# A change to a kernel

A Trainium2 kernel in raw Bass. Each change is traced through the code before it is run; then its result is given, and at the end why.

## The inputs

From the reference program:

~~~python
D_MODEL = 1024
BATCH = 1
SEQ = 128
DEPTH = 2
DEC_BATCH = 1
DEC_SEQ = 256
PAST_LEN = 128
GRID_W = 64
D_CONV = 512
CONV_WIDTH = 31
N_HEADS_B = 4
HEAD_DIM_B = 64
D_ATTN = N_HEADS_B * 2 * HEAD_DIM_B
D_IN_EVEN = 2 * D_CONV + 3 * D_ATTN
D_MIX_OUT = D_CONV + D_ATTN
N_FOURIER_GROUPS = 4
N_EXPERT_GROUPS = 4
EXPERTS_PER_GROUP = 4
N_EXPERTS = N_EXPERT_GROUPS * EXPERTS_PER_GROUP
TOP_K_IN_GROUP = 2
D_EXPERT = 512
ROPE_BASE = 10000.0
Q_BLOCK = 128
N_ATTN_LAYERS = (DEPTH + 1) // 2
N_FOURIER_LAYERS = DEPTH // 2
EPS = 1e-6
kernel_name = 'hybrid_diffusion_conv_diffattn_fnet_hmoe_step'
~~~

The reference program's inputs, by name, type and shape:

~~~text
x_prompt: float32 [1, 128, 1024]
x_sample: float32 [1, 256, 1024]
cache_k: float32 [1, 1, 128, 4, 128]
cache_v: float32 [1, 1, 128, 4, 128]
c: float32 [1, 1024]
c_ctx: float32 [1024]
w_mod: float32 [2, 1024, 6144]
b_mod: float32 [2, 6144]
norm1_g: float32 [2, 1024]
norm2_g: float32 [2, 1024]
w_in_even: float32 [1, 1024, 2560]
conv_w: float32 [1, 31, 512]
conv_b: float32 [1, 512]
conv_ln_g: float32 [1, 512]
conv_ln_b: float32 [1, 512]
lambda_q1: float32 [1, 64]
lambda_k1: float32 [1, 64]
lambda_q2: float32 [1, 64]
lambda_k2: float32 [1, 64]
subln_g: float32 [1, 128]
w_out_even: float32 [1, 1024, 1024]
w_fnet: float32 [1, 1024, 1024]
w_router_group: float32 [2, 1024, 4]
b_router_group: float32 [2, 4]
w_router_expert: float32 [2, 1024, 16]
b_router_expert: float32 [2, 16]
w_gate_exp: float32 [2, 16, 1024, 512]
w_up_exp: float32 [2, 16, 1024, 512]
w_down_exp: float32 [2, 16, 512, 1024]
final_norm_g: float32 [1024]
~~~

## The kernel

This version passes the check below. Parts that the changes do not touch are left out, as marked.

~~~python
import numpy as np
import concourse.bass as bass
from concourse import mybir
from contextlib import ExitStack
D = 1024
TOK = 384
TB = 3
NE = 16
SLOTS = 2 * TOK
F = 512
UNIT = 2048
RAW, SPL = 6, 3
# ... lines 13 to 18 left out
BIG = 100000.0
CAP = 96
GROUPS = 3
# ... lines 22 to 42 left out
C_ID, C_TRI, C_ONE = 0, 128, 256
# ... lines 44 to 47 left out
C_HALF = 620
C_SC = 636
# ... lines 50 to 56 stand in the diff
    c = np.zeros((128, C_ALL), np.float32)
    p = np.arange(128)
# ... lines 59 to 64 left out
        for half, pos in enumerate((j // 64, j % 64)):
# ... lines 66 to 71 left out
    for b in range(4):
        c[:, C_EP + 17 * b:C_EP + 17 * b + 16] = (CAP * b + p)[:, None]
        c[:, C_EP + 17 * b + 16] = BIG
        c[:, C_P + b] = p + CAP * b
# ... lines 76 to 81 stand in the diff
        c[:, C_SEL + i] = p % 32 == i
# ... lines 83 to 98 left out
def build(nc, x_prompt, x_sample, cache_k, cache_v, c, c_ctx, w_mod, b_mod, norm1_g, norm2_g, w_in_even,
# ... lines 100 to 103 left out
    f32, f32r, i32 = mybir.dt.float32, mybir.dt.float32r, mybir.dt.int32
    ACT, ALU, AX = mybir.ActivationFunctionType, mybir.AluOpType, mybir.AxisListType
    ds = bass.ds
    ctx = ExitStack()
    with ctx:
        def sem(name):
            return ctx.enter_context(nc.semaphore(name))
        at = [16512]
        def place(name, words, dt=f32, shape=None, over=None):
            off = over if over is not None else at[0]
            if over is None:
                at[0] += -(-4 * words // 32) * 32
            return nc.alloc_sbuf_tensor_at(name, [128] + list(shape or [words]), dt, offset=off)
# ... lines 117 to 123 left out
        o_th, o_tl = at[0], at[0] + 12 * D
# ... lines 125 to 134 left out
        par = place("par", 6 * D, f32, [3, 2, D])
        mrt = place("mrt", 768, f32, [3, 256], over=o_par + 16 * D)
        bz = place("bz", 1024, f32, [4, 256], over=o_par + 20 * D)
# ... lines 138 to 143 left out
        o_s = at[0]
# ... lines 145 to 151 left out
        xg = place("xg", 1024, over=o_s)
        xg1 = place("xg1", 1024, over=o_h)
        sg = place("sg", 512, over=o_s + 4096)
        hid = place("hid", 512, over=o_s + 6144)
        yrow = place("yrow", 1024, over=o_s + 8192)
        yT = place("yT", 3 * D, f32, [8, TOK], over=o_s + 4096)
        lgT = place("lgT", TOK, over=o_s + 16896)
# ... lines 159 to 165 stand in the diff
        hTo = place("hTo", 512, f32, [4, 128], over=o_s + 16384)
        P = place("P", 3072, f32, [2, 2, 768], over=o_s)
        dftt = place("dftt", 2304, over=o_s + 12288)
        assert o_s + 12288 + 9216 <= end_s
        cst = place("cst", C_N)
# ... lines 171 to 188 left out
        lams = place("lams", 8)
        sub = place("sub", 128)
        wr = place("wr", 160, f32, [8, 20])
        brt = place("brt", 40, f32, [2, 20])
# ... lines 193 to 198 stand in the diff
        mxi = place("mxi", 8, i32)
        assert at[0] <= 229344, at[0]
        ps = ctx.enter_context(nc.psum_tensor("ps", [128, 8, 512], f32))
        ident = cst[:, C_ID:C_ID + 128]
        modd = nc.dram_tensor("modd", [4, 2, 3, D], f32).ap()
        def quads(t, row):
            return t[row::32, :]
        modx = nc.dram_tensor("modx", [3, 2, 3 * D], f32).ap()
# ... lines 207 to 218 stand in the diff
        s_hf, s_hfa, s_mh, s_ml = sem("first_h"), sem("first_h_act"), sem("first_hi"), sem("first_lo")
        s_gate, s_plain, s_pev = sem("gates_in"), sem("plain_used"), sem("plain_evac")
        s_mxs, s_mset, s_mdone = [sem(f"products_stored{i}") for i in range(2)], sem("set_in"), sem("set_done")
        s_sq, s_rstd, s_h = sem("sq_sum"), sem("rstd"), sem("h_ready")
# ... lines 223 to 233 stand in the diff
        s_yo, s_y = sem("proj_added"), sem("y_ready")
# ... lines 235 to 242 left out
        s_xsc, s_xtp, s_xT = sem("x_scattered"), sem("x_picked"), sem("x_T")
        s_xg = [sem(f"x_gathered{i}") for i in range(2)]
        s_sg, s_hid, s_hT = sem("silu_gate"), sem("hidden"), sem("hid_T")
# ... lines 246 to 251 stand in the diff
        s_dch, s_pch, s_ach = sem("dve_chain"), sem("pool_chain"), sem("act_chain")
        OV = [{n: sem(f"ov{l}_{n}") for n in ("g", "i", "u", "tp", "xt", "sg", "hid", "htp", "ht", "y", "st")}
# ... lines 254 to 257 left out
        hid_ps = ps[:, 2:5, 0:256].rearrange("p s (g n) -> p s g n", g=2)
# ... lines 259 to 264 stand in the diff
        block = ctx.enter_context(nc.Block())
        @block.sync
        def _(sp):
# ... lines 268 to 281 left out
            def load(r, src, k=None):
                if r >= RAW:
                    sp.wait_ge(*freed(r - RAW))
                dst = raw[:, r % RAW, :]
# ... lines 286 to 296 left out
            def overflow_loads(l):
                O = OV[l]
# ... lines 299 to 355 left out
        def hold(pool, signal, value):
            pool.wait_ge(signal, value)
            pool.sem_inc(s_hold, 1)
        def overflow_pool(pool, l):
            O = OV[l]
            pool.wait_ge(s_mx, l + 1)
            cnt = pool.value_load(mxi[0:1, 0:1], min_val=0, max_val=TOK)
            with pool.If(cnt > CAP):
                for b in (1, 2, 3):
                    with pool.Fori(0, NE) as e:
                        n0 = NE * (b - 1)
                        hold(pool, O["i"], e + (17 * (b - 1) + 1))
                        pool.indirect_dma_start(
                            out=xg[0:CAP, :], out_offset=None, in_=xs,
                            in_offset=bass.IndirectOffsetOnAxis(ap=gix[0:CAP, 0:1], axis=0),
                            bounds_check=SLOTS - 1, oob_is_err=False).then_inc(O["g"], 16)
# ... lines 372 to 379 stand in the diff
            def link(ins):
                n[0] += 1
                ins.then_inc(s_pch, 1)
                pool.wait_ge(s_pch, n[0])
# ... lines 384 to 391 stand in the diff
                for c in range(3):
                    pool.dma_start(quads(bz[:, c, :], i), b_mod[0, D * c:D * c + D].rearrange("(j n) -> j n", j=4)).then_inc(s_bmod, 16)
                pool.dma_start(quads(bz[:, 3, :], i), norm1_g[0].rearrange("(j n) -> j n", j=4)).then_inc(s_bmod, 16)
            nc.gpsimd.memset(zpad[:], 0.0).then_inc(s_zp, 1)
            def load_par(m):
                for cond in range(2):
                    pool.dma_start(par[:, 0:2, cond, :], modd[m, cond, 0:2, :].partition_broadcast(128)).then_inc(s_par, 16)
            def load_gate(m):
                pool.dma_start(par[:, 2, :, :], modd[m, :, 2, :].partition_broadcast(128)).then_inc(s_gate, 16)
# ... lines 401 to 420 left out
            for l in range(2):
# ... lines 422 to 424 left out
                if l == 0:
                    pool.wait_ge(s_plain, 7)
                    for i, v in enumerate((lambda_q1, lambda_k1, lambda_q2, lambda_k2)):
                        pool.dma_start(lamv[:, i, :], v[0].partition_broadcast(128)).then_inc(s_yin, 16)
                    pool.dma_start(lnb[:, 0, :], conv_ln_g[0].partition_broadcast(128)).then_inc(s_yin, 16)
                    pool.dma_start(lnb[:, 1, :], conv_ln_b[0].partition_broadcast(128)).then_inc(s_yin, 16)
                    pool.dma_start(sub[:], subln_g[0].partition_broadcast(128)).then_inc(s_yin, 16)
                    for m in range(2):
                        pool.dma_start(brt[:, m, 0:4], b_router_group[m].partition_broadcast(128)).then_inc(s_yin, 16)
                        pool.dma_start(brt[:, m, 4:20], b_router_expert[m].partition_broadcast(128)).then_inc(s_yin, 16)
# ... lines 435 to 440 stand in the diff
                            if tap > 1:
# ... lines 442 to 493 left out
                for t in range(TB):
                    for k in range(2):
                        pool.indirect_dma_start(
                            out=xs, out_offset=bass.IndirectOffsetOnAxis(ap=di[:, 3 * k + t:3 * k + t + 1], axis=0),
                            in_=h[:, t, :], in_offset=None, bounds_check=SLOTS - 1, oob_is_err=False).then_inc(s_xsc, 16)
                def gather(e):
                    for s in range(GROUPS):
                        pool.indirect_dma_start(
                            out=xg3[e % 2][:, s, :], out_offset=None, in_=xs4,
                            in_offset=bass.IndirectOffsetOnAxis(ap=stab[:, 16 * s + e:16 * s + e + 1], axis=0),
                            bounds_check=4 * SLOTS - 1, oob_is_err=False).then_inc(s_xg[e % 2], 16)
                def scatter(e):
                    pool.wait_ge(s_yev, NE * l + e + 1)
                    for s in range(GROUPS):
                        pool.indirect_dma_start(
                            out=ysl4, out_offset=bass.IndirectOffsetOnAxis(ap=stab[:, 16 * s + e:16 * s + e + 1], axis=0),
                            in_=yrow3[:, s, :], in_offset=None, bounds_check=4 * SLOTS - 1, oob_is_err=False).then_inc(s_ysc, 16)
                pool.wait_ge(s_zp, l + 2)
                pool.wait_ge(s_mx, l + 1)
                pool.wait_ge(s_xsc, 96 * (l + 1))
# ... lines 514 to 536 stand in the diff
                else:
                    pool.dma_start(par[:, 0, 0, :], final_norm_g.partition_broadcast(128)).then_inc(s_par, 16)
                if l == 0:
                    pool.wait_ge(s_gu, 1)
# ... lines 541 to 548 left out
        def _(pe):
            def mm(out, a, b, start, stop):
                return nc.tensor.matmul(out, a, b, start=start, stop=stop)
# ... lines 552 to 560 left out
            def plain(q, bank):
                r, kp = plain_ring(q), q % 4
                pe.wait_ge(s_raw[r % RAW], 16 * (r // RAW + 1))
                if q == 16:
                    pe.wait_ge(s_mrow, 3)
                if kp == 0 and q >= 20:
                    pe.wait_ge(s_pev, q // 4 - 4)
                w = raw[:, r % RAW, :].rearrange("p (k n) -> p k n", k=2)
                for k in range(2):
                    for j in range(4):
                        last = mm(ps[32 * j:32 * j + 32, bank, 0:256], cS[:, 2 * kp + k, :], w[:, k, 256 * j:256 * j + 256],
                                  kp + k == 0, kp + k == 4)
                last.then_inc(s_plain, 1)
# ... lines 574 to 583 left out
            def project(g0, l):
# ... lines 585 to 633 left out
                for t in range(TB):
                    last = mm(ps[:, 6, 20 * t:20 * t + 20], lgT[:, 128 * t:128 * t + 128], cst[:, C_SEL:C_SEL + 20], True, True)
                last.then_inc(s_lg, 1)
            pe.wait_ge(s_sil, 1)
            for q in range(4):
                plain(q, 6)
            pe.wait_ge(s_cst, 16)
# ... lines 641 to 651 stand in the diff
            for c in range(2):
# ... lines 653 to 657 left out
            for l in range(2):
                if l == 0:
# ... lines 660 to 687 left out
                    for q in range(8, 12):
                        plain(q, 7)
                    for i in range(4):
# ... lines 691 to 697 stand in the diff
                        if j == 3:
# ... lines 699 to 794 left out
                tri, one = cst[:, C_TRI:C_TRI + 128], cst[:, C_ONE:C_ONE + 128]
                sel = rt[:, 320:368]
# ... lines 797 to 799 left out
                def count(n, i, by):
                    return n if i is None else i * (2 * by) + n
# ... lines 802 to 834 left out
                def expert(e, i=None):
                    pe.wait_ge(s_xT, count(NE * l + e + 1, i, 1))
                    if e or l:
                        pe.wait_ge(s_hid, count(NE * l + e, i, 1))
                    into_hidden(e, 0, i)
                    into_hidden(e, 1, i)
                    if e:
                        pe.wait_ge(s_hT, count(NE * l + e, i, 1))
                        if e > 1 or l:
                            pe.wait_ge(s_yev, count(NE * l + e - 1, i, 1))
                        out_of_hidden(e - 1, 0, i)
                        out_of_hidden(e - 1, 1, i)
# ... lines 847 to 858 left out
                O = OV[l]
                pe.wait_ge(s_mx, l + 1)
                cnt = pe.value_load(mxi[0:1, 0:1], min_val=0, max_val=TOK)
                with pe.If(cnt > CAP):
                    for b in (1, 2, 3):
                        with pe.Fori(0, NE) as e:
# ... lines 865 to 871 left out
                            for u in range(6):
                                if u == 4:
                                    pe.wait_ge(O["hid"], e + (n0 + 1))
# ... lines 875 to 877 left out
                                    last.then_inc(O["htp"], 1)
                                    pe.wait_ge(O["ht"], e + (n0 + 1))
                                pe.wait_ge(O["w"][u % 2], e * 48 + 16 * (3 * n0 + u // 2 + 1))
                                if u < 4:
                                    w = wov[:, u % 2, :].rearrange("p (k n) -> p k n", k=4)
                                    for k in range(4):
                                        kk = 4 * (u % 2) + k
                                        last = mm(ps[0:CAP, 2 + u // 2, :], xTo[:, kk, 0:CAP], w[:, k, :], kk == 0, kk == 7)
                                else:
                                    w = wov[:, u % 2, :].rearrange("p (k n) -> p k n", k=2)
                                    for k in range(2):
                                        kk = 2 * (u - 4) + k
# ... lines 890 to 900 stand in the diff
            cnt = act.value_load(mxi[0:1, 0:1], min_val=0, max_val=TOK)
            with act.If(cnt > CAP):
                for b in (1, 2, 3):
                    with act.Fori(0, NE) as e:
                        n0 = NE * (b - 1)
                        act.wait_ge(O["tp"], e + (n0 + 1))
                        for j in range(2):
                            last = nc.scalar.activation(xTo[:, 4 * j:4 * j + 4, 0:CAP],
                                                        ps[:, j, :].rearrange("p (k n) -> p k n", k=4)[:, :, 0:CAP], ACT.Copy)
                        last.then_inc(O["xt"], 1)
                        act.wait_ge(O["u"], e * 6 + (6 * n0 + 4))
                        nc.scalar.activation(sg[0:CAP, :], ps[0:CAP, 2, :], ACT.Silu).then_inc(O["sg"], 1)
                        act.wait_ge(O["htp"], e + (n0 + 1))
                        nc.scalar.activation(hTo[:, :, 0:CAP], ps[:, 4, :].rearrange("p (k n) -> p k n", k=4)[:, :, 0:CAP],
# ... lines 915 to 921 stand in the diff
                n = 16 * (ring(g) // RAW + 1)
                act.wait_ge(s_raw[ring(g) % RAW], n if i is None else i * 16 + n)
                if WF <= g < WF + SPL:
                    act.wait_ge(s_dn, 2 * NE)
                elif g >= SPL:
                    act.wait_ge(s_unit, g - SPL + 1 if i is None else i * 6 + (g - SPL + 1))
                nc.scalar.activation(H[:, g % SPL, :], raw[:, ring(g) % RAW, :], ACT.Copy).then_inc(s_hi, 1)
            def squares(added=None):
                for t in range(TB):
                    if added is not None:
                        act.wait_ge(s_gu, added + t + 1)
                    nc.scalar.activation(h[:, t, :], y[:, t, :], ACT.Square, accum_out=small[:, t:t + 1]).then_inc(s_sq, 1)
            def t_hi(r):
                for t in range(TB):
                    act.wait_ge(s_tp, 3 * r + t + 1)
                    for b in range(2):
                        nc.scalar.activation(hTh[:, 4 * b:4 * b + 4, 128 * t:128 * t + 128],
                                             ps[:, 2 * t + b, :].rearrange("p (k n) -> p k n", k=4), ACT.Copy).then_inc(s_th, 1)
            def f_hi(q):
                act.wait_ge(s_s2, q + 1)
                for oc in range(2):
                    nc.scalar.activation(hTh[:, 2 * q + oc, :], ps[:, 4 + 2 * (q % 2) + oc, 0:TOK], ACT.Copy).then_inc(s_fh, 1)
            act.dma_start(cT[:, 0, :], c_ctx.rearrange("(p k) -> p k", p=128)).then_inc(s_cT, 16)
            act.dma_start(cT[:, 1, :], c[0].rearrange("(p k) -> p k", p=128)).then_inc(s_cT, 16)
            act.dma_start(cst[:], consts[:, 0:C_N]).then_inc(s_cst, 16)
# ... lines 947 to 950 left out
            act.wait_ge(s_cz, 1)
# ... lines 952 to 958 stand in the diff
                if ci >= 2:
                    act.wait_ge(s_mxs[ci % 2], 32 * (ci // 2))
                nc.scalar.activation(mrow2[:, ci % 2, :], ps[:, bank, 0:256], ACT.Copy).then_inc(s_pev, 1)
                act.wait_ge(s_pev, ci + 1)
                for cond in range(2):
                    act.dma_start(modx[ci // 3, cond, D * (ci % 3):D * (ci % 3) + D].rearrange("(j n) -> j n", j=4),
                                  quads(mrow2[:, ci % 2, :], cond)).then_inc(s_mxs[ci % 2], 16)
            def count(n, i, by):
                return n if i is None else i * (2 * by) + n
            for l in range(2):
# ... lines 969 to 978 left out
                if l == 0:
# ... lines 980 to 997 left out
                    def sigmoid_out(j, b):
# ... lines 999 to 1001 left out
                        nc.scalar.activation(sig[:], ps[:, b:b + 2, 0:TOK], ACT.Sigmoid).then_inc(s_sig, 1)
                    def qkv_out(j, b, dst):
                        act.wait_ge(s_unit, WIN + j + 1)
                        nc.scalar.activation(dst, ps[:, b:b + 3, 0:256], ACT.Copy).then_inc(s_qkv, 1)
                    def products(t0, t1):
                        for tap in range(t0, t1):
                            src = zpad[:, 0, tap:tap + CL]
                            if tap:
                                if tap > 2:
# ... lines 1011 to 1017 stand in the diff
                    sigmoid_out(0, 6)
# ... lines 1019 to 1034 left out
                    qkv_out(7, 4, h[:, :, 768:1024])
# ... lines 1036 to 1042 stand in the diff
                        act.wait_ge(s_atp, j + 1)
                        nc.scalar.activation(dst, ps[:, j, :].rearrange("p (k n) -> p k n", k=4), ACT.Copy,
# ... lines 1045 to 1055 left out
                    for u in range(12):
# ... lines 1057 to 1071 left out
                        dst = cat[:, t, 512 + 128 * hd:640 + 128 * hd]
# ... lines 1073 to 1088 left out
                        chunk_out(j)
# ... lines 1090 to 1097 stand in the diff
                        act.wait_ge(s_s1, q + 1)
                        for jj in range(2):
                            nc.scalar.activation(
                                P[:, q % 2, jj, :].rearrange("p (s n) -> p s n", s=2)[:, :, 128:384],
                                ps[:, 2 * jj + 1, :].rearrange("p (s n) -> p s n", s=2), ACT.Copy).then_inc(s_Pa, 1)
# ... lines 1103 to 1109 left out
                nc.scalar.activation(lgT[:], ps[:, 7, 0:TOK], ACT.Copy).then_inc(s_lgc, 1)
                act.wait_ge(s_rg, 2 * l + 1)
                nc.scalar.activation(rt[:, 72:84], rt[:, 60:72], ACT.Exp).then_inc(s_re, 1)
                act.wait_ge(s_rg, 2 * l + 2)
                nc.scalar.activation(rt[:, 303:306], rt[:, 300:303], ACT.Exp).then_inc(s_re, 1)
                def silu_gate(e, i=None):
                    act.wait_ge(s_pair, count(2 * (NE * l + e + 1), i, 2))
                    if e or l:
                        act.wait_ge(s_hid, count(NE * l + e, i, 1))
# ... lines 1119 to 1127 stand in the diff
                        y_rows(e - 1, i)
                act.wait_ge(s_xtp, l + 1)
                for b in range(2):
                    last = nc.scalar.activation(
                        xT[:, 0, :, 128 * b:128 * b + 128].rearrange("p s (k n) -> p k s n", k=4),
# ... lines 1133 to 1139 stand in the diff
                    expert(3, i)
                expert(14)
                expert(15)
# ... lines 1143 to 1145 left out
            for t in range(TB):
                act.wait_ge(s_h, 12 + t + 1)
                dst = y_prompt[0] if t == 0 else y_sample[0, 128 * (t - 1):128 * t, :]
                act.dma_start(dst, h[:, t, :]).then_inc(s_out, 16)
            act.wait_ge(s_out, 48)
        def route(dve, link, l):
# ... lines 1152 to 1164 left out
            ml, d, oh1, sel, oh2, ml2, pos, t16 = (v(132, 16), v(180, 16), v(228, 16), v(320, 16), v(368, 16), v(416, 16),
                                                  v(464, 16), v(512, 16))
            m1, m2 = rt[:, 276:279], rt[:, 279:282]
            dm, r, w1, w2, rp = rt[:, 300:303], rt[:, 303:306], rt[:, 306:309], rt[:, 309:312], rt[:, 312:315]
            df, gt, mx = rt[:, 560:566], rt[:, 640:708], rt[:, 708:709]
# ... lines 1170 to 1191 left out
            V.tensor_tensor(sel, oh1, oh2, ALU.add).then_inc(s_sel, 1)
# ... lines 1193 to 1200 left out
            cnt, c01, tot, rank = v(512, 16), rt[:, 416:432], rt[:, 432:448], rt[:, 568:571].unsqueeze(2)
            link(V.tensor_copy(cnt, ps[:, 7, 48:96].rearrange("p (t w) -> p t w", t=3)))
            link(V.tensor_copy(pos, ps[:, 7, 0:48].rearrange("p (t w) -> p t w", t=3)))
            link(V.tensor_tensor(c01, cnt[:, 0, :], cnt[:, 1, :], ALU.add))
# ... lines 1205 to 1210 stand in the diff
            link(V.memset(rt[:, 592:640], 0.0))
            sums = [rt[:, 592:616], rt[:, 616:640]]
            link(V.tensor_tensor(tot, c01, cnt[:, 2, :], ALU.add))
            link(V.tensor_copy(sums[0][:, 8:24], tot))
            for i, k in enumerate((1, 2, 4, 8)):
                a, b = sums[i % 2], sums[1 - i % 2]
                link(V.tensor_tensor(b[:, 8:24], a[:, 8:24], a[:, 8 - k:24 - k], ALU.add))
            off = sums[1][:, 8:24]
# ... lines 1219 to 1223 left out
            V.tensor_copy(di[:, 0:6], df).then_inc(s_route, 1)
# ... lines 1225 to 1230 left out
            link(V.tensor_tensor(gtab[:, 0:68], gt, cst[:, C_EP:C_EP + 68], ALU.add))
            for s in range(GROUPS):
                link(V.tensor_scalar(gt[:, 0:16], tot, cst[:, C_ET + s:C_ET + s + 1], 4 * BIG, ALU.is_le, ALU.mult))
                link(V.tensor_scalar(gt[:, 16:32], off, 4.0, cst[:, C_ES + s:C_ES + s + 1], ALU.mult, ALU.add))
                link(V.tensor_tensor(stab[:, 16 * s:16 * s + 16], gt[:, 0:16], gt[:, 16:32], ALU.add))
# ... lines 1236 to 1241 stand in the diff
            def link(ins):
                n[0] += 1
                ins.then_inc(s_dch, 1)
                dve.wait_ge(s_dch, n[0])
            def rest(g, i=None):
                dve.wait_ge(s_hi, g + 1 if i is None else i * 6 + (g + 1))
                nc.vector.tensor_tensor(L[:, g % SPL, :], raw[:, ring(g) % RAW, :], H[:, g % SPL, :].bitcast(f32),
                                        ALU.subtract).then_inc(s_lo, 1)
            def count(n, i, by):
                return n if i is None else i * (2 * by) + n
# ... lines 1252 to 1289 left out
            def project(g0):
# ... lines 1291 to 1303 left out
                for j in range(4):
# ... lines 1305 to 1320 left out
                    if j == 0:
                        dve.wait_ge(s_cbp, l + 1)
                        nc.vector.tensor_tensor(cb[:], ps[:, 3, 64:104].rearrange("p (c w) -> p c w", c=2),
                                                brt[:, l, :].unsqueeze(1).to_broadcast([128, 2, 20]), ALU.add).then_inc(s_cb, 1)
                    if j == 3:
                        last.then_inc(s_hj, 1)
                        nc.vector.memset(rt[:, 719:720], 0.0).then_inc(s_y, 1)
# ... lines 1328 to 1333 stand in the diff
                    dve.wait_ge(s_rstd, 1)
                    for t in range(TB):
# ... lines 1336 to 1371 left out
                    def glu(i, b):
                        dve.wait_ge(s_unit, WIN + 2 * i + 2)
                        dve.wait_ge(s_sig, i + 1)
                        for t0, t1, o in ((0, 128, PAD), (128, 384, ZS)):
# ... lines 1376 to 1382 stand in the diff
                    rest(WIN + 4)
# ... lines 1384 to 1389 left out
                        taps(ALONE + 7 * i, ALONE + 7 * i + 7)
# ... lines 1391 to 1397 stand in the diff
                        nk = 128 if u < 4 else 384
                        dve.wait_ge(s_sc, u + 1)
                        b = 2 * (u % 2)
                        nc.vector.tensor_reduce(out=small[:, 64 + 2 * u:66 + 2 * u], in_=ps[:, b:b + 2, 0:nk], axis=AX.X,
# ... lines 1402 to 1469 left out
                def x_transposed(e, i=None):
                    dve.wait_ge(s_xT, count(NE * l + e, i, 1))
                    dve.wait_ge(s_xg[e % 2], count(48 * ((NE // 2 - 1 + e % 2) * l + (e + 1) // 2), i, 24))
                    if e > 1 or l:
                        dve.wait_ge(s_pair, count(2 * (NE * l + e - 1), i, 2))
                    nc.vector.transpose(xT[:, e % 2, :, :].rearrange("p s (k n) -> p s k n", k=8),
                                        xg3[e % 2].rearrange("p s (n k) -> p s k n", k=8)).then_inc(s_xT, 1)
                def hidden(e, i=None):
                    dve.wait_ge(s_sg, count(NE * l + e + 1, i, 1))
                    if e or l:
                        dve.wait_ge(s_hT, count(NE * l + e, i, 1))
                    nc.vector.tensor_tensor(hid3, hid_ps[:, :, 1, :], sg3, ALU.mult).then_inc(s_hid, 1)
                    dve.wait_ge(s_hid, count(NE * l + e + 1, i, 1))
                    if e > 1 or l:
                        dve.wait_ge(s_dn, count(2 * (NE * l + e - 1), i, 2))
                    nc.vector.transpose(hT[:, e % 2, :, :].rearrange("p s (k n) -> p s k n", k=4),
                                        hid3.rearrange("p s (n k) -> p s k n", k=4)).then_inc(s_hT, 1)
                def expert(e, i=None):
                    if e + 1 < NE:
                        x_transposed(e + 1, i)
# ... lines 1490 to 1500 stand in the diff
                    for b in (1, 2, 3):
                        if b > 1:
                            dve.wait_ge(O["i"], 17 * (b - 1))
                        nc.vector.tensor_copy(gix[:, 0:1], gtab[:, 17 * b:17 * b + 1]).then_inc(O["i"], 1)
                        with dve.Fori(0, NE) as e:
                            dve.wait_ge(O["sg"], e + (NE * (b - 1) + 1))
# ... lines 1507 to 1521 stand in the diff
            for t in range(TB):
                dve.wait_ge(s_rstd, 4 + t + 1)
                nc.vector.scalar_tensor_tensor(out=h[:, t, :], in0=y[:, t, :], scalar=small[:, 3 + t:4 + t],
                                               in1=par[:, 0, 0, :], op0=ALU.mult, op1=ALU.mult).then_inc(s_h, 1)
# ... lines 1526 to 1549 left out
~~~

## The check

Each version is built for the chip and then run in the instruction-level simulator with its race detector on. The run must end, and the outputs must be finite and agree with the reference within bounds. A version can fail by a data race, a semaphore race, a deadlock, NaN or inf, wrong values, a read of memory that it has not written, or a refusal by the build. The simulator fills memory that was never written with NaN and refuses most reads of bytes that still belong to an earlier tile. The race detector takes semaphore waits and drains, with what follows from them, as order. Queue order serves between TensorE's matmuls and transposes, except in the row-tile case below; on another engine it does not order a compute instruction's write after an earlier compute instruction's read, whatever the distance. It also counts as data races, when nothing orders them, two engines on one PSUM bank and 32-partition quadrant, reads included; two matmuls from different row tiles of one tiling mode into one bank and quadrant; and two Pool instructions in which different Q7 cores both read or both write the same 16 partitions, the cores being counted from each operand's start partition. A wait on an engine's compute instruction covers its earlier compute instructions. Most reads of SBUF or PSUM bytes last written under another tensor's name are refused, padding included.

## Change 1, to the kernel above

~~~diff
--- before.py
+++ after.py
@@ -50,7 +50,9 @@
 C_SEL = 637
 C_ES = 657
 C_ET = 660
-C_N = 663
+C_EU = 663
+C_N = 666
+LATE = 2
 C_ALL = C_N + 128
 W_IN_ORDER = (2, 0, 3, 1, 4, 5, 6, 7, 8, 9)
 def constants():
@@ -76,6 +78,7 @@
     for s in range(GROUPS):
         c[:, C_ES + s] = 4 * (32 * s + p % 32) + p // 32
         c[:, C_ET + s] = 32 * s + p % 32
+        c[:, C_EU + s] = 32 * s + p % 32 + 1
     c[:, C_HALF:C_HALF + 16] = -0.5
     c[:, C_N:C_ALL] = 1 + p[None, :]
     for i in range(20):
@@ -159,7 +162,10 @@
         junk = place("junk", 768, f32, [3, 256], over=o_s + 18432)
         ga = place("ga", 1024, over=o_s + 12288)
         gb = place("gb", 1024, over=o_s + 16384)
-        pairs = [(ga, gb), (xg, yrow), (place("ga2", 1024, over=o_th), place("gb2", 1024, over=o_th + 4096))]
+        pairs = [(xg1[:], h[:, 1, :]), (h[:, 2, :], xg[:]), (ga[:], gb[:])]
+        yrow15 = place("yrow15", 768, f32, [3, 256], over=o_th + 9216)
+        share = place("share", LATE * GROUPS * TOK, f32, [LATE, GROUPS, TOK], over=o_tl)
+        wrow = place("wrow", 4 * TOK, f32, [4, TOK], over=o_s + 12288)
         oh = place("oh", 288, f32, [3, CAP], over=o_s + 12288)
         iota = place("iota", 128, over=o_s + 16384)
         xTo = place("xTo", 1024, f32, [8, 128], over=o_s + 12288)
@@ -193,6 +199,9 @@
         small = place("small", 160)
         rt = place("rt", 720)
         di = place("di", 8, i32)
+        die = place("die", 8, i32)
+        dio = place("dio", 8, i32)
+        wcol = place("wcol", 64, f32, [2, 32])
         gtab = place("gtab", 68, i32)
         stab = place("stab", 48, i32)
         gix = place("gix", 8, i32)
@@ -207,12 +216,13 @@
         xs = nc.dram_tensor("xs", [SLOTS, D], f32).ap()
         xs4 = xs.rearrange("r (j n) -> (r j) n", j=4)
         ysl = nc.dram_tensor("ysl", [SLOTS, D], f32).ap()
+        wcd = nc.dram_tensor("wcd", [2, 12, 128], f32).ap()
         ysl4 = ysl.rearrange("r (j n) -> (r j) n", j=4)
         s_raw = [sem(f"raw_loaded{i}") for i in range(RING)]
         s_hi, s_lo, s_unit = sem("unit_rounded"), sem("unit_split"), sem("unit_used")
         s_pair, s_dn = sem("gate_up_used"), sem("down_used")
         s_cst, s_small, s_yin, s_cT = sem("consts_in"), sem("small_in"), sem("y_in"), sem("cond_in")
-        s_bmod, s_zb = sem("bias_in"), sem("bias_zero")
+        s_bmod = sem("bias_in")
         s_sil, s_cz = sem("cond_silu"), sem("cond_zero")
         s_mrow, s_mst, s_par = sem("mod_row"), sem("gate_stored"), sem("par_in")
         s_yx, s_mtp, s_mcol = sem("x_in"), sem("mod_transposed"), sem("mod_columns")
@@ -223,11 +233,11 @@
         s_tp, s_th, s_tl = sem("transposed"), sem("t_hi"), sem("t_lo")
         s_sig, s_z, s_qkv = sem("sigmoid"), sem("glu"), sem("qkv_out")
         s_zp, s_rope = sem("pads_zero"), sem("rope")
-        s_cwt, s_cw = sem("taps_transposed"), sem("taps_ready")
+        s_cw = sem("taps_transposed_then_ready")
         s_cach, s_kv = sem("cache_in"), sem("kv_stored")
         s_atp, s_aT, s_sc, s_nm, s_p = sem("qk_transposed"), sem("qk_T"), sem("scores"), sem("neg_max"), sem("probs")
         s_w, s_wtp, s_wT, s_pv, s_o = sem("weights"), sem("w_transposed"), sem("w_T"), sem("pv"), sem("o_out")
-        s_lam, s_le, s_rso, s_on = sem("lam_dots"), sem("lam_exp"), sem("o_rstd"), sem("o_normed")
+        s_lam, s_rso, s_on = sem("lam_dots_then_exps"), sem("o_rstd"), sem("o_normed")
         s_tap, s_prod, s_ptap = sem("taps_added"), sem("tap_products"), sem("tap_products_added")
         s_conv, s_ztp, s_zv, s_rsz, s_zn, s_zs = (sem("conv_done"), sem("z_transposed"), sem("z_var"), sem("z_rstd"),
                                                  sem("z_normed"), sem("z_silu"))
@@ -246,6 +256,7 @@
         s_yev, s_ysc = sem("y_evac"), sem("y_scattered")
         s_iota, s_oh = sem("slots_in"), sem("slots_of_tokens")
         s_ga, s_gu = [sem(f"pair_gathered{t}") for t in range(TB)], sem("pair_used")
+        s_wcol, s_wrow, s_oc = sem("late_columns_then_pairs_zero"), sem("late_rows"), sem("late_added")
         s_dft, s_s1, s_Pa, s_Pd, s_s2 = sem("dft_in"), sem("dft_stage1"), sem("P_act"), sem("P_dve"), sem("dft_stage2")
         s_fh, s_fl = sem("f_hi"), sem("f_lo")
         s_out, s_hold = sem("out_stored"), sem("pool_held")
@@ -259,6 +270,7 @@
         sg3 = sg[:, 0:384].rearrange("p (s n) -> p s n", s=GROUPS)
         hid3 = hid[:, 0:384].rearrange("p (s n) -> p s n", s=GROUPS)
         yrow3 = yrow[:, 0:768].rearrange("p (s n) -> p s n", s=GROUPS)
+        late_ps = [ps[:, 0:4, 0:256], ps[:, 4:8, 256:512], ps[:, 0:4, 256:512]]
         xg3 = [t[:, 0:768].rearrange("p (s n) -> p s n", s=GROUPS) for t in (xg, xg1)]
         def expert_src(l, e, u):
             return wexp[u // 2][l, ds(e, 1), :, (u % 2) * UNIT:(u % 2 + 1) * UNIT].rearrange("a p n -> p (a n)")
@@ -372,8 +384,15 @@
                         hold(pool, O["y"], e * 2 + (2 * n0 + 2))
                         pool.indirect_dma_start(
                             out=ysl, out_offset=bass.IndirectOffsetOnAxis(ap=gix[0:CAP, 0:1], axis=0),
-                            in_=yrow[0:CAP, :], in_offset=None, bounds_check=SLOTS - 1, oob_is_err=False).then_inc(O["st"], 16)
+                            in_=h[0:CAP, 2, :], in_offset=None, bounds_check=SLOTS - 1, oob_is_err=False).then_inc(O["st"], 16)
                         hold(pool, O["st"], e * 16 + 16 * (n0 + 1))
+                for t in range(TB):
+                    hold(pool, O["i"], 51 + t + 1)
+                    for k, dst in enumerate(pairs[0]):
+                        pool.indirect_dma_start(
+                            out=dst, out_offset=None, in_=ysl,
+                            in_offset=bass.IndirectOffsetOnAxis(ap=dio[:, 3 * k + t:3 * k + t + 1], axis=0),
+                            bounds_check=SLOTS - 1, oob_is_err=False).then_inc(O["g"], 16)
         @block.gpsimd
         def _(pool):
             n = [0]
@@ -384,8 +403,7 @@
             def root(out, in_, tmp, scale, w, done):
                 link(nc.gpsimd.tensor_scalar(tmp, in_, scale, EPS, ALU.mult, ALU.add))
                 nc.gpsimd.tensor_tensor(out, tmp, cst[:, C_HALF:C_HALF + w], ALU.pow).then_inc(done, 1)
-            nc.gpsimd.memset(bz[:], 0.0).then_inc(s_zb, 1)
-            pool.wait_ge(s_zb, 1)
+            link(nc.gpsimd.memset(bz[:], 0.0))
             pool.dma_start(cwr[0:31, :], conv_w[0]).then_inc(s_small, 16)
             pool.dma_start(cwr[31:32, :], conv_b[0:1, :]).then_inc(s_small, 16)
             for i in range(2):
@@ -435,6 +453,8 @@
                     pool.wait_ge(s_h, 3)
                     pool.dma_start(ck[:], cache_k[0, 0].rearrange("s h e -> s (h e)")).then_inc(s_cach, 16)
                     pool.dma_start(cv[:], cache_v[0, 0].rearrange("s h e -> s (h e)")).then_inc(s_cach, 16)
+                    for i in range(2):
+                        pool.dma_start(ysl[TOK * i:TOK * i + TOK].rearrange("(t p) n -> p t n", p=128), y[:]).then_inc(s_cach, 16)
                     def taps(t0, t1):
                         for tap in range(t0, t1):
                             pool.wait_ge(s_prod, tap + 1)
@@ -514,23 +534,22 @@
                 pool.wait_ge(s_xtp, l + 1)
                 gather(1)
                 gather(2)
-                for e in range(1, NE):
+                for e in range(1, NE - LATE + 1):
                     if e + 2 < NE:
                         pool.wait_ge(s_xT, NE * l + e + 1)
                         gather(e + 2)
-                    if e == NE - 2 and l == 0:
+                    if e == NE - 4 and l == 0:
                         finish(2)
                     scatter(e - 1)
-                scatter(NE - 1)
-                pool.wait_ge(s_ysc, 768 * (l + 1))
-                overflow_pool(pool, l)
+                pool.wait_ge(s_ysc, 48 * (NE - LATE) * (l + 1))
+                pool.wait_ge(s_wcol, 2 * l + 2)
                 for t in range(TB):
                     for k, dst in enumerate(pairs[t]):
                         pool.indirect_dma_start(
-                            out=dst[:], out_offset=None, in_=ysl,
-                            in_offset=bass.IndirectOffsetOnAxis(ap=di[:, 3 * k + t:3 * k + t + 1], axis=0),
+                            out=dst, out_offset=None, in_=ysl,
+                            in_offset=bass.IndirectOffsetOnAxis(ap=die[:, 3 * k + t:3 * k + t + 1], axis=0),
                             bounds_check=SLOTS - 1, oob_is_err=False).then_inc(s_ga[t], 16)
-                pool.wait_ge(s_dn, 2 * NE * (l + 1))
+                overflow_pool(pool, l)
                 if l == 0:
                     pool.wait_ge(s_mdone, 32)
                     load_par(2)
@@ -641,11 +660,11 @@
             pe.wait_ge(s_small, 32)
             for i in range(4):
                 last = nc.tensor.transpose(ps[:, 5, 32 * i:32 * i + 32], cwr[0:32, 128 * i:128 * i + 128], cst[0:32, 0:32])
-            last.then_inc(s_cwt, 1)
+            last.then_inc(s_cw, 1)
             for t in range(TB):
                 pe.wait_ge(s_h, t + 1)
                 if t == 2:
-                    pe.wait_ge(s_cw, 1)
+                    pe.wait_ge(s_cw, 2)
                 transposed(h, 0, t)
                 plain(4 + t, 7)
             plain(7, 7)
@@ -691,7 +710,7 @@
                         pe.wait_ge(s_qkv, i + 1)
                         qkv_unit(6 + i, 4 * (i % 2))
                     pe.wait_ge(s_qkv, 6)
-                    pe.wait_ge(s_cach, 32)
+                    pe.wait_ge(s_cach, 64)
                     srcs = [h[:, 0, 512:1024], h[:, 0, 0:512], ck[:, :], h[:, 1, 512:1024], h[:, 2, 512:1024],
                             h[:, 1, 0:512], h[:, 2, 0:512]]
                     for j, src in enumerate(srcs):
@@ -890,11 +909,26 @@
                                         for o in range(2):
                                             last = mm(ps[0:CAP, 5 + o, :], hTo[:, kk, 0:CAP], w[:, k, 512 * o:512 * o + 512], kk == 0, kk == 3)
                                 last.then_inc(O["u"], 1)
+                    pe.wait_ge(O["y"], 6 * NE)
+                def late(t, e):
+                    rows = (yrow3, yrow15)[e]
+                    for s in range(GROUPS):
+                        for j in range(4):
+                            g = slice(32 * j, 32 * j + 32)
+                            last = mm(late_ps[t][:, j, :], share[g, e, s, 128 * t:128 * t + 128], rows[g, s, :],
+                                      e + s == 0, e + s == LATE + GROUPS - 2)
+                    return last
+                late(0, 0)
+                pe.wait_ge(s_yev, NE * (l + 1))
+                late(0, 1).then_inc(s_oc, 1)
+                late(1, 0)
+                late(1, 1).then_inc(s_oc, 1)
+                pe.wait_ge(s_gu, 3 * l + 1)
+                late(2, 0)
+                late(2, 1).then_inc(s_oc, 1)
                 if l == 0:
-                    for t in range(TB):
-                        pe.wait_ge(s_ga[t], 32)
                     for q in range(40, 48):
-                        plain(q, q // 44)
+                        plain(q, 4 + q // 44)
         def overflow_act(act, l):
             O = OV[l]
             act.wait_ge(s_mx, l + 1)
@@ -915,7 +949,7 @@
                                              ACT.Copy).then_inc(O["ht"], 1)
                         act.wait_ge(O["u"], e * 6 + (6 * n0 + 6))
                         for o in range(2):
-                            nc.scalar.activation(yrow[0:CAP, 512 * o:512 * o + 512], ps[0:CAP, 5 + o, :], ACT.Copy).then_inc(O["y"], 1)
+                            nc.scalar.activation(h[0:CAP, 2, 512 * o:512 * o + 512], ps[0:CAP, 5 + o, :], ACT.Copy).then_inc(O["y"], 1)
         @block.scalar
         def _(act):
             def split(g, i=None):
@@ -952,7 +986,7 @@
             nc.scalar.activation(cS[:, :, 0:2].rearrange("p k c -> p c k"), cT[:], ACT.Silu).then_inc(s_sil, 1)
             act.wait_ge(s_yx, 32)
             squares()
-            act.wait_ge(s_cwt, 1)
+            act.wait_ge(s_cw, 1)
             nc.scalar.activation(cw[:].rearrange("p a b -> p (a b)"), ps[:, 5, 0:128], ACT.Copy).then_inc(s_cw, 1)
             def rows(ci, bank):
                 act.wait_ge(s_plain, 4 * ci + 16)
@@ -1011,7 +1045,7 @@
                                     act.wait_ge(s_ptap, tap - 2)
                                 ins = nc.scalar.activation(prod[:, tap % 2, :], src, ACT.Copy, scale=cw[:, 0, tap:tap + 1])
                             else:
-                                act.wait_ge(s_cw, 1)
+                                act.wait_ge(s_cw, 2)
                                 act.wait_ge(s_z, 2)
                                 ins = nc.scalar.activation(conv[:, 0, :], src, ACT.Identity, bias=cw[:, 0, 31:32], scale=cw[:, 0, 0:1])
                             ins.then_inc(s_prod, 1)
@@ -1036,7 +1070,7 @@
                     qkv_out(8, 0, vt[:, :, 0:256])
                     qkv_out(9, 4, vt[:, :, 256:512])
                     act.wait_ge(s_lam, 1)
-                    nc.scalar.activation(lams[:, 2:4], lams[:, 0:2], ACT.Exp).then_inc(s_le, 1)
+                    nc.scalar.activation(lams[:, 2:4], lams[:, 0:2], ACT.Exp).then_inc(s_lam, 1)
                     dsts = [kT[:, :, 0:128], qT[:, :, 0:128], kT[:, :, 128:256], kT[:, :, 256:384], kT[:, :, 384:512],
                             qT[:, :, 128:256], qT[:, :, 256:384]]
                     for j, dst in enumerate(dsts):
@@ -1090,8 +1124,8 @@
                 else:
                     router_in(1)
                     squares(0)
-                    rows(7, 0)
-                    rows(8, 1)
+                    rows(7, 4)
+                    rows(8, 5)
                     for j in range(SPL):
                         split(WF + j)
                     for q in range(4):
@@ -1119,9 +1153,9 @@
                     nc.scalar.activation(sg3, hid_ps[:, :, 0, :], ACT.Silu).then_inc(s_sg, 1)
                 def y_rows(e, i=None):
                     act.wait_ge(s_dn, count(2 * (NE * l + e + 1), i, 2))
-                    if e or l:
-                        act.wait_ge(s_ysc, count(48 * (NE * l + e), i, 48))
-                    nc.scalar.activation(yrow3, ps[:, 5:8, 0:256], ACT.Copy).then_inc(s_yev, 1)
+                    if (e or l) and e + 1 < NE:
+                        act.wait_ge(s_ysc, count(48 * ((NE - LATE) * l + e), i, 48))
+                    nc.scalar.activation(yrow15[:] if e + 1 == NE else yrow3, ps[:, 5:8, 0:256], ACT.Copy).then_inc(s_yev, 1)
                 def expert(e, i=None):
                     silu_gate(e, i)
                     if e:
@@ -1133,7 +1167,12 @@
                         ps[:, b, :].rearrange("p (k n) -> p k n", k=4)[:, :, 0:CAP].rearrange("p k (s n) -> p k s n", s=GROUPS), ACT.Copy)
                 last.then_inc(s_xT, 1)
                 expert(0)
+                act.wait_ge(s_wcol, 2 * l + 1)
+                for a in range(4):
+                    act.dma_start(wcd[l, :, 32 * a:32 * a + 32], wcol[32 * a:32 * a + 12, 1, :]).then_inc(s_wrow, 16)
                 expert(1)
+                act.wait_ge(s_wrow, 80 * l + 64)
+                act.dma_start(wrow[:], wcd[l].rearrange("(q t) p -> q (t p)", q=4).partition_broadcast(128)).then_inc(s_wrow, 16)
                 with act.Fori(0, 6) as i:
                     nc.scalar.activation(small[:, 159:160], cst[:, C_ONE:C_ONE + 1], ACT.Silu).then_inc(s_ach, 1)
                     expert(2, i)
@@ -1205,6 +1244,9 @@
             link(V.tensor_tensor(pos[:, 1, :], pos[:, 1, :], cnt[:, 0, :], ALU.add))
             link(V.tensor_tensor(pos[:, 2, :], pos[:, 2, :], c01, ALU.add))
             link(V.scalar_tensor_tensor(out=rank, in0=pos[:, :, 0:1], scalar=1.0, in1=sel[:, :, 0:1], op0=ALU.add, op1=ALU.mult))
+            col = wcol[:, 0, 0:12].rearrange("p (q t) -> p t q", q=4)
+            link(V.scalar_tensor_tensor(out=col[:, :, 0:2], in0=pos[:, :, NE - LATE:NE], scalar=1.0, in1=sel[:, :, NE - LATE:NE],
+                                        op0=ALU.add, op1=ALU.mult))
             dve.wait_ge(s_iota, 16 * (l + 1))
             V.tensor_tensor(oh[:], iota[:, 0:CAP].unsqueeze(1).to_broadcast([128, 3, CAP]), rank.to_broadcast([128, 3, CAP]),
                             ALU.is_equal).then_inc(s_oh, 1)
@@ -1236,6 +1278,22 @@
             link(V.tensor_reduce(out=mx, in_=tot, axis=AX.X, op=ALU.max))
             V.tensor_copy(mxi[:, 0:1], mx).then_inc(s_mx, 1)
             dve.wait_ge(s_mx, l + 1)
+            place_in, over, early = rt[:, 0:6], rt[:, 6:12], rt[:, 12:18]
+            for k, one in enumerate((oh1, oh2)):
+                link(V.tensor_tensor(t16, one, off.unsqueeze(1).to_broadcast([128, 3, 16]), ALU.mult))
+                link(V.tensor_reduce(out=place_in[:, 3 * k:3 * k + 3], in_=t16, axis=AX.X, op=ALU.add))
+            link(V.tensor_tensor(place_in, df, place_in, ALU.subtract))
+            link(V.tensor_scalar(over, place_in, float(CAP), BIG, ALU.is_lt, ALU.mult))
+            V.tensor_tensor(dio[:, 0:6], over, df, ALU.add)
+            link(V.tensor_scalar(early, place_in, float(CAP), BIG, ALU.is_ge, ALU.mult))
+            link(V.tensor_tensor(early, early, df, ALU.add))
+            link(V.tensor_scalar(over, df, off[:, NE - LATE:NE - LATE + 1], BIG, ALU.is_ge, ALU.mult))
+            V.tensor_tensor(die[:, 0:6], early, over, ALU.add)
+            share1, share2 = rt[:, 18:24].rearrange("p (t e) -> p t e", t=3), rt[:, 24:30].rearrange("p (t e) -> p t e", t=3)
+            link(V.tensor_tensor(share1, oh1[:, :, NE - LATE:NE], w1.unsqueeze(2).to_broadcast([128, 3, LATE]), ALU.mult))
+            link(V.tensor_tensor(share2, oh2[:, :, NE - LATE:NE], w2.unsqueeze(2).to_broadcast([128, 3, LATE]), ALU.mult))
+            link(V.tensor_tensor(col[:, :, 2:4], share1, share2, ALU.add))
+            V.transpose(wcol[:, 1, :], wcol[:, 0, :]).then_inc(s_wcol, 1)
         @block.vector
         def _(dve):
             n = [0]
@@ -1328,6 +1386,7 @@
                     if j == 0:
                         rest(g0 + SPL)
             nc.vector.memset(cS[:], 0.0).then_inc(s_cz, 1)
+            nc.vector.memset(wcol[:], 0.0)
             for l in range(2):
                 if l == 0:
                     dve.wait_ge(s_yx, 32)
@@ -1376,7 +1435,7 @@
                             nc.vector.tensor_tensor(zpad[:, 2 * i:2 * i + 2, o:o + t1 - t0], ps[:, b:b + 2, t0:t1], sig[:, :, t0:t1],
                                                     ALU.mult).then_inc(s_z, 1)
                     dve.wait_ge(s_zp, 1)
-                    dve.wait_ge(s_cw, 1)
+                    dve.wait_ge(s_cw, 2)
                     rest(WIN + 3)
                     glu(0, 0)
                     taps(0, 2)
@@ -1391,7 +1450,7 @@
                     dve.wait_ge(s_plain, 12)
                     nc.vector.tensor_tensor(mrt[:, 2, :], ps[:, 7, 0:256], bz[:, 2, :], ALU.add).then_inc(s_mrow, 1)
                     taps(ALONE + 28, FIRST)
-                    dve.wait_ge(s_le, 1)
+                    dve.wait_ge(s_lam, 2)
                     link(nc.vector.tensor_tensor(lams[:, 4:5], lams[:, 3:4], lams[:, 2:3], ALU.subtract))
                     link(nc.vector.tensor_scalar(lams[:, 5:6], lams[:, 4:5], -0.2, None, ALU.add))
                     def neg_max(u):
@@ -1490,11 +1549,31 @@
                     hidden(e, i)
                 expert(0)
                 expert(1)
+                dve.wait_ge(s_wrow, 80 * (l + 1))
+                for e in range(LATE):
+                    for s in range(GROUPS):
+                        nc.vector.scalar_tensor_tensor(out=share[:, e, s, :], in0=wrow[:, e, :], scalar=cst[:, C_EU + s:C_EU + s + 1],
+                                                       in1=wrow[:, LATE + e, :], op0=ALU.is_equal, op1=ALU.mult)
+                nc.vector.memset(h[:, 1:3, :], 0.0)
                 with dve.Fori(0, 6) as i:
                     expert(2, i)
                     expert(3, i)
-                expert(14)
-                expert(15)
+                x_transposed(15)
+                dve.wait_ge(s_xT, NE * l + 16)
+                for t in (xg1, xg, ga, gb):
+                    last = nc.vector.memset(t[:], 0.0)
+                last.then_inc(s_wcol, 1)
+                hidden(14)
+                hidden(15)
+                dve.wait_ge(s_gate, 32 * (l + 1))
+                for t in range(TB):
+                    dve.wait_ge(s_ga[t], 32 * (l + 1))
+                    first, second = pairs[t]
+                    link(nc.vector.tensor_scalar(first, first, rt[:, 306 + t:307 + t], None, ALU.mult))
+                    link(nc.vector.scalar_tensor_tensor(out=second, in0=second, scalar=rt[:, 309 + t:310 + t], in1=first,
+                                                        op0=ALU.mult, op1=ALU.add))
+                    link(nc.vector.tensor_tensor(second, second, par[:, 2, min(t, 1), :], ALU.mult))
+                    link(nc.vector.tensor_tensor(y[:, t, :], y[:, t, :], second, ALU.add))
                 O = OV[l]
                 cnt = dve.value_load(mxi[0:1, 0:1], min_val=0, max_val=TOK)
                 with dve.If(cnt > CAP):
@@ -1507,15 +1586,25 @@
                             nc.vector.tensor_tensor(hid[0:CAP, :], ps[0:CAP, 3, :], sg[0:CAP, :], ALU.mult).then_inc(O["hid"], 1)
                             dve.wait_ge(O["st"], e * 16 + 16 * (NE * (b - 1) + 1))
                             nc.vector.tensor_copy(gix[:, 0:1], gtab[:, ds(e + (17 * b + 1), 1)]).then_inc(O["i"], 1)
-                dve.wait_ge(s_gate, 32 * (l + 1))
+                    first, second = pairs[0]
+                    for t in range(TB):
+                        nc.vector.memset(first, 0.0)
+                        nc.vector.memset(second, 0.0).then_inc(O["i"], 1)
+                        dve.wait_ge(O["g"], 48 * NE + 32 * (t + 1))
+                        nc.vector.tensor_scalar(first, first, rt[:, 306 + t:307 + t], None, ALU.mult).then_inc(O["hid"], 1)
+                        dve.wait_ge(O["hid"], 3 * NE + 4 * t + 1)
+                        nc.vector.scalar_tensor_tensor(out=second, in0=second, scalar=rt[:, 309 + t:310 + t], in1=first,
+                                                       op0=ALU.mult, op1=ALU.add).then_inc(O["hid"], 1)
+                        dve.wait_ge(O["hid"], 3 * NE + 4 * t + 2)
+                        nc.vector.tensor_tensor(second, second, par[:, 2, min(t, 1), :], ALU.mult).then_inc(O["hid"], 1)
+                        dve.wait_ge(O["hid"], 3 * NE + 4 * t + 3)
+                        nc.vector.tensor_tensor(y[:, t, :], y[:, t, :], second, ALU.add).then_inc(O["hid"], 1)
+                        dve.wait_ge(O["hid"], 3 * NE + 4 * t + 4)
                 for t in range(TB):
-                    dve.wait_ge(s_ga[t], 32 * (l + 1))
-                    ga, gb = pairs[t]
-                    link(nc.vector.tensor_scalar(ga[:], ga[:], rt[:, 306 + t:307 + t], None, ALU.mult))
-                    link(nc.vector.scalar_tensor_tensor(out=gb[:], in0=gb[:], scalar=rt[:, 309 + t:310 + t], in1=ga[:],
-                                                        op0=ALU.mult, op1=ALU.add))
-                    link(nc.vector.tensor_tensor(gb[:], gb[:], par[:, 2, min(t, 1), :], ALU.mult))
-                    nc.vector.tensor_tensor(y[:, t, :], y[:, t, :], gb[:], ALU.add).then_inc(s_gu, 1)
+                    dve.wait_ge(s_oc, 3 * l + t + 1)
+                    rows = h[:, t, :].rearrange("p (j n) -> p j n", j=4)
+                    link(nc.vector.tensor_tensor(rows, late_ps[t], par[:, 2, min(t, 1), :].rearrange("p (j n) -> p j n", j=4), ALU.mult))
+                    nc.vector.tensor_tensor(y[:, t, :], y[:, t, :], h[:, t, :], ALU.add).then_inc(s_gu, 1)
                 dve.wait_ge(s_gu, 3 * l + 3)
                 nc.vector.memset(rt[:, 719:720], 0.0).then_inc(s_y, 1)
             dve.wait_ge(s_par, 112)
~~~

### Trace

1. The hunks in order.
- Constants: `C_EU` = 663..665 holds 32s + p%32 + 1; `C_N` = 666; `LATE` = 2.
- Placements: new `pairs` (xg1, h[:,1]), (h[:,2], xg), (ga, gb); `yrow15` at o_th+9216; `share` at o_tl; `wrow` at o_s+12288; `die`, `dio`, `wcol`; DRAM `wcd`.
- Semaphores: `s_zb` removed; `s_cwt` merged into `s_cw`; `s_le` merged into `s_lam`; `s_wcol`, `s_wrow`, `s_oc` added.
- `late_ps`: banks 0-3 cols 0:256, banks 4-7 cols 256:512, banks 0-3 cols 256:512.
- Pool: overflow scatter from h[:,2]; `dio` gathers; `ysl` prefilled from y on `s_cach`; 14 scatters; `die` gathers before `overflow_pool`; the `s_dn` wait removed.
- PE: `s_cw` 2, `s_cach` 64; `late` matmuls; `plain` 40..47 into banks 4 and 5; the `s_ga` waits removed.
- ACT: `rows(7,4)`, `rows(8,5)`; `y_rows(15)` into `yrow15`; DMAs wcol→wcd→wrow.
- DVE: `col`, `dio`, `die`, transpose in `route`; `share`; memsets; the combine moved; the late add.

2. Merged semaphores. `s_cw`: PE increments to 1, ACT waits for 1 and increments to 2, the consumers wait for 2. Each value has one possible source. `s_lam` has the same chain (DVE 1, ACT 2). `s_cach` takes four DMAs of 16, and the wait for 64 is the full count. `s_wrow`: 4×16 = 64, then one DMA issued behind `wait_ge(s_wrow, 80*l+64)` gives 80 per layer, which matches DVE's `80*(l+1)`. `s_wcol`: the transpose gives 2l+1, the last memset 2l+2, both on DVE. These close on their counts.

3. `s_ysc`. Pool's loop `range(1, 15)` scatters experts 0..13, 3 DMAs each: 48×14 = 672 per layer, equal to the wait `48*(NE-LATE)*(l+1)`. ACT `y_rows(e)`: l=0, e=1 waits 48; e=14 waits 672; l=1, e=0 waits 672. `y_rows(15)` skips the wait and writes `yrow15`. `yrow3` then keeps expert 14 for `late(·,0)`. Gathers e+2 cover 3..15 for e = 1..13. The counts agree.

4. Shapes of `late`. Could the matmul be refused? lhsT is `share[g, e, s, 128t:128t+128]` (K=32, M=128) and rhs is `rows[g, s, :]` (K=32, N=256). Both start at partition 32j, and the output starts at partition 0 with 128 partitions. The Trainium skill's page "TensorE: Matmul & The Clock Gate" states that the row tile follows the operands' start partition at 0/32/64/96, so j selects row tile j. The start flag falls at e=s=0 and the stop at e+s=3, that is e=1, s=2. The operands are legal.

5. Row tiles within one `late` call. Row tile j writes `late_ps[t][:, j, :]`, which is bank j for t=0 and t=2 and bank 4+j for t=1. Each bank receives one row tile only across all six calls. The start of t=2 clears the bits of banks 0-3 after t=0's group has ended, and the data stays. DVE's read of `late_ps[0]` precedes the `s_gu` increment 3l+1, which PE awaits before `late(2,0)`. Bank-sharing among the late matmuls is closed by that wait.

6. Late t=1 against ACT. Banks 5-7 are read by `y_rows(15)`; `pe.wait_ge(s_yev, NE*(l+1))` stands before `late(0,1)`, hence before `late(1,0)`. DVE's read of banks 4-7 waits `s_oc` ≥ 3l+2. While it reads, PE writes banks 0-3 (t=2), which are disjoint.

7. What follows `late(2,1)` on PE for l=0: `plain(q, 4 + q//44)`, so q=40..43 go to bank 4 and q=44..47 to bank 5. Is DVE's read of `late_ps[1]` = `ps[:, 4:8, 256:512]` ordered before them? PE's waits since t=1:
- `s_gu` ≥ 1, incremented by t=0's add. It covers DVE's earlier instructions only; the t=1 multiply comes later in DVE's stream.
- `plain(40)`: `s_raw`, a weight load, and `s_pev` ≥ 40//4−4 = 6. By `act.wait_ge(s_pev, ci+1)`, `rows(ci)` brings `s_pev` to ci+1, so 6 is `rows(5)`. `rows(7)` is the one that waits `s_plain` ≥ 44 for these units, and `rows(5)` waits only 36, so it belongs to earlier units.
- `plain(44)` waits `s_pev` ≥ 7, `rows(6)` with `s_plain` ≥ 40, again earlier than plain 40's output.

None of these follows `s_gu` = 2. PE issues `late(2,·)` (24 matmuls) and goes on to write `ps[32j:32j+32, 4, 0:256]` for all four quadrants, while DVE, released by `s_oc` ≥ 2, reads bank 4 cols 256:512 on all 128 partitions. The Trainium skill's page "PSUM — Partial Sum Buffer" says two engines on one bank and quadrant collide even at disjoint columns. The loads behind `s_raw` wait on `freed(r-RAW)`, whose lines are left out; the printed form ties a slot to its previous consumer, and no printed line ties it to `s_gu`. The result is an unordered PE write and DVE read on bank 4, and likewise bank 5.

8. `late(0,0)` has no wait of its own before banks 0-3. `hid_ps` covers banks 2-4, read by `hidden(15)`; `out_of_hidden(15)` behind `s_hT` would cover it, but those lines are left out. `share` is written on DVE before later `s_xT` increments that PE awaits. `yrow3` (expert 14) needs `s_yev` ≥ 15; in `expert(e)` the wait before `out_of_hidden(e-1)` is NE·l+e−1, which gives 15 for the tail, whose lines are left out.

9. DVE neighbours. The multiply into `rows = h[:, t]` follows reads of h[:,1], h[:,2] in the combine, each closed by `link`. `dio`'s write reads `over`; the rewrite of `over` comes two linked instructions later, and the wait on a later DVE instruction covers the earlier read. `early` is rewritten under `link`. The memsets of xg1 and xg follow `wait_ge(s_xT, NE*l+16)`.

10. Aliases. `wrow` spans o_s+12288..18432 (6144 B) over `oh`, `iota`, `ga`, `gb` and the upper part of `lgT`. Its DMA follows `s_wcol` 2l+1; `oh`'s PE reader precedes `s_xtp`, which ACT awaits earlier. `ga`, `gb`, `xg`, `xg1` are memset under their own names before the skipping gathers. `xg1` lies at o_h, over h[:,0], and `memset(h[:, 1:3])` avoids it. The t=0 multiply rewrites h[:,0] under `h` before it is read. `share` is 9216 B within o_tl; `yrow15` ends at o_th+12288 = o_tl. `wcol` is zeroed once, and the transpose reads all 32 columns of half 0.

11. Space. Growth is 32+32+256 B plus at most 32 B for `cst`. The total cannot be formed from the printed lines.

12. Weighing. Counts, operands and aliases close. The fault that stands on the printed lines is step 7: plain 40 writes bank 4 at the end of layer 0's experts with no semaphore path from DVE's read of `late_ps[1]`. The missing order holds on every schedule, and it arises before any output is compared. The forecast is a data race, a PSUM bank conflict between TensorE and VectorE.

Verdict before the run: it fails with a data race (chance of passing: 20 in 100).

### Result

The version failed with a data race.

~~~text
PsumBankConflict: PSUM bank conflict (core 0): PE WRITE(ps) and the earlier DVE READ(ps) both use PSUM bank 4, partitions 0-31, and nothing orders them: the earlier instruction is DVE instruction #416 and engine PE is only synchronized with DVE instructions through #415.
Prior Instruction I-8464 : DVE TensorTensor wait:S[late_added]>=2 out=[dt.float32@h_54_set+1024:[[3072, 128], [1, 1024]]] in=[dt.float32@ps_set+2304:[[4096, 128], [512, 4], [1, 256]], dt.float32@par_64_set+5120:[[6144, 128], [1, 1024]]] op=AluOpType.mult  update:S[dve_chain]++1
Current Instruction I-4927 :  PE Matmult wait:S[plain_evac]>=6 out=[dt.float32@ps_set+2048:[[4096, 32], [1, 256]]] in=[dt.float32@raw_49_set:[[12288, 128], [1, 256]], dt.float32@cS_100_set:[[256, 128], [1, 32]]] start_tensor_calc=True stop_tensor_calc=False tile_size=(128, 32) tile_position=(0, 0) 
~~~

## Trying a fix

Step 7 found this: DVE #416, waiting `s_oc` ≥ 2, is the t=1 multiply reading `late_ps[1]`; PE's write, waiting `s_pev` ≥ 6, is `plain(40, 4)`. PE knows DVE only through #415. A wait for `s_gu` ≥ 2 must precede both bank 4 and bank 5 units.

~~~diff
--- before.py
+++ after.py
@@ -928,4 +928,5 @@
                 late(2, 1).then_inc(s_oc, 1)
                 if l == 0:
+                    pe.wait_ge(s_gu, 2)
                     for q in range(40, 48):
                         plain(q, 4 + q // 44)
~~~

In layer 0, the t=1 add raises `s_gu` to 2 after the linked multiply has read banks 4-7, so both the bank 4 and bank 5 units become ordered. No cycle appears: that add needs only `s_oc` ≥ 2, which PE has already signalled. Space and counts stay unchanged. The remaining risk is a fault hidden behind the first: bank reuse into layer 1 and the tail before `late(0, 0)` rest partly on left-out lines. Chance of passing: 77 in 100.

The patched version passed the check.

The run confirms that the wait clears the reported conflict and that no other shows in the simulator; the patched version was not run on a chip. It cures the fault for banks 4 and 5, keeps the whole change and gives up only the start of units 40 to 47 before the t = 1 add has ended. "needs only `s_oc` ≥ 2" is too narrow: the t = 1 add also follows the t = 0 add, which PE already awaits.

## Why change 1 failed

The rule that decides the case comes from the check: two engines on one PSUM bank and 32-partition quadrant need an order between them, whichever columns they touch. Before the change `plain(q, q // 44)` wrote banks 0 and 1, and the late read did not exist.

On a chip the results would be harmed if the two overlap (not run): the Trainium skill's page "PSUM — Partial Sum Buffer" reports `PSUM_COLLISION` and mostly wrong read data even at disjoint columns of a bank.

The trace in hindsight. Step 7 decided it and named the reported pair. One detail of step 10 is false, without bearing on the verdict: `lgT` is 1536 B at o_s+16896, so `wrow`, which ends at o_s+18432, covers all of it and not only its upper part. The same list leaves out `yT`, `xTo`, `hTo` and `dftt`, which `wrow` also overlaps. Step 7's remark on `freed(r-RAW)` and parts of step 8 rested on left-out lines. The message settles the first, since the loads bring PE no later order with DVE. The patched version passes, so step 8's doubts about `late(0,0)` and `yrow3` raise nothing in the simulator. Bank 5, named in step 7, was not reported; the same wait covers it.

To carry over. When a change moves a matmul to another PSUM bank or adds an engine's access to a bank, list every access to that bank and quadrant, disjoint columns included. Then check that every two of them on different engines are ordered, one way or the other. Where the write comes second, some wait before it must reach an increment that follows that particular read; here the increment after the t = 0 read did not serve for the t = 1 read.
